# A change to a kernel

A Trainium2 kernel in Tile. Each change is traced through the code before it is run; then its result is given, and at the end why.

## The inputs

From the reference program:

~~~python
D_MODEL = 2048
BATCH = 1
SEQ = 256
DEPTH = 2
N_MIXERS = 2
N_A_LAYERS = (DEPTH + 1) // 2
N_B_LAYERS = DEPTH // 2
BRANCH_WIDTH = D_MODEL
SGU_CHUNK = 128
SGU_GROUPS = 16
SGU_GROUP_WIDTH = BRANCH_WIDTH // SGU_GROUPS
MOBA_HEADS = 16
MOBA_HEAD_DIM = BRANCH_WIDTH // MOBA_HEADS
MOBA_BLOCK = 256
MOBA_TOP_K = 3
MOBA_Q_CHUNK = 16
PLE_DIM = 256
LN_EPS = 1e-5
DEEPNORM_ALPHA = (2 * DEPTH) ** 0.25
DEEPNORM_BETA = (8 * DEPTH) ** -0.25
kernel_name = "hybrid_sgu_moba_deepnorm_ple"
_drawn_inputs = setup_inputs
def setup_inputs(seed: int = 0) -> dict:
    key = jax.random.key(seed)
    ks = jax.random.split(key, 14)
    D, W = D_MODEL, BRANCH_WIDTH
    f32 = jnp.float32
    x = jax.random.normal(ks[0], (BATCH, SEQ, D), f32)
    p = jax.random.normal(ks[1], (DEPTH, BATCH, SEQ, PLE_DIM), f32)
    w_in_a = jax.random.normal(ks[2], (N_A_LAYERS, D, 3 * W), f32) * D ** -0.5
    sgu_norm_g = 1.0 + 0.05 * jax.random.normal(ks[3], (N_A_LAYERS, W), f32)
    sgu_norm_b = 0.05 * jax.random.normal(ks[4], (N_A_LAYERS, W), f32)
    w_s = jax.random.normal(ks[5], (N_A_LAYERS, SGU_GROUPS, SGU_CHUNK, SGU_CHUNK), f32) * SGU_CHUNK ** -0.5
    b_s = 1.0 + 0.1 * jax.random.normal(ks[6], (N_A_LAYERS, SGU_GROUPS, SGU_CHUNK), f32)
    w_in_b = jax.random.normal(ks[7], (N_B_LAYERS, D, 4 * W), f32) * D ** -0.5
    w_out = jax.random.normal(ks[8], (DEPTH, W, D), f32) * (W ** -0.5 * DEEPNORM_BETA)
    ln_g = 1.0 + 0.05 * jax.random.normal(ks[9], (DEPTH, D), f32)
    ln_b = 0.05 * jax.random.normal(ks[10], (DEPTH, D), f32)
    w_ple_gate = jax.random.normal(ks[11], (DEPTH, D, D), f32) * D ** -0.5
    w_ple_proj = jax.random.normal(ks[12], (DEPTH, PLE_DIM, D), f32) * PLE_DIM ** -0.5
    return {"x": x, "p": p, "w_in_a": w_in_a, "sgu_norm_g": sgu_norm_g,
            "sgu_norm_b": sgu_norm_b, "w_s": w_s, "b_s": b_s, "w_in_b": w_in_b,
            "w_out": w_out, "ln_g": ln_g, "ln_b": ln_b,
            "w_ple_gate": w_ple_gate, "w_ple_proj": w_ple_proj}
def setup_inputs(seed=0):
    import zlib
    import numpy as np
    out = dict(_drawn_inputs(seed))
    spreads = {}
    factors = {'sgu_norm_g': 23.188, 'sgu_norm_b': 22.864, 'b_s': 5.06}
    for name, (base, spread) in spreads.items():
        noise = np.random.default_rng([zlib.crc32(name.encode()), seed]).standard_normal(out[name].shape)
        drawn = base * np.exp(spread * noise) if base else spread * noise
        out[name] = __import__('jax').numpy.asarray(drawn.astype(out[name].dtype))
    for name, factor in factors.items():
        out[name] = (out[name] * factor).astype(out[name].dtype)
    return out
~~~

## The kernel

This version passes the check below. Lines that stand in the diff are not repeated here, as marked.

~~~python
from contextlib import ExitStack
import concourse.bass as bass
import concourse.tile as tile
from concourse import mybir
from concourse._compat import with_exitstack
from concourse.masks import make_identity
F32 = mybir.dt.float32
F32R = mybir.dt.float32r
AF = mybir.ActivationFunctionType
ALU = mybir.AluOpType
P = 128
D = 2048
S = 256
KT = D // P
NM = S // P
NS = D // 512
PLE = 256
DEPTH = 2
EPS = 1e-5
ALPHA = (2 * DEPTH) ** 0.25
HD = 128
QK_SCALE = HD ** -0.5
MASKED = -3.0e38
AHEAD = 2
# ... lines 25 to 32 stand in the diff
def decoder_trunk(ctx: ExitStack, tc: tile.TileContext, xT, pT, wv_a, wu_a, wz_a, w_sT, b_s,
                  wv_b, wqkz_b, w_out, w_gate, w_proj, cols, out):
    nc = tc.nc
    consts = ctx.enter_context(tc.tile_pool(name="consts", bufs=1))
# ... lines 37 to 47 stand in the diff
        return t.rearrange("p (i s) -> p i s", i=2)
    def split(src, n="s", g=2):
        t = t4(n).rearrange("p (g h s) -> p g h s", g=g, h=2)
        src = src.rearrange("p (g s) -> p g s", g=g)
# ... lines 52 to 106 stand in the diff
    def tick():
        due = [t for t in later if t[0] <= 1]
# ... lines 109 to 152 stand in the diff
                    three(i, m, [n])
        else:
            for i in range(len(ks)):
# ... lines 156 to 161 stand in the diff
    xs = [None] * KT
    def load_x(k):
# ... lines 164 to 170 stand in the diff
            c = raw[:, i * S:(i + 1) * S]
            nc.sync.dma_start(c, xT[:, i, :])
            nc.scalar.activation(t[:, i, 0, :], c, AF.Copy)
            nc.vector.tensor_sub(t[:, i, 1, :], c, f32(t[:, i, 0, :]))
# ... lines 175 to 181 stand in the diff
        nc.sync.dma_start(raw, w_sT[:, c])
# ... lines 183 to 200 stand in the diff
    vb = [[bank("v") for _ in range(NS)] for _ in range(NM)]
    for k in range(KT):
        order = None
        if k < 2:
            order = [(m, n) for n in range(NS) for m in range(NM)]
        elif k == KT - 1:
            order = [(m, n) for m in range(NM) for n in range(NS)]
# ... lines 208 to 417 stand in the diff
        banks = [[bank("y") for _ in range(2)] for _ in range(NM)]
        for c in range(KT // 2):
# ... lines 420 to 440 stand in the diff
        mx = small.tile([P, NM], F32, name="mx")
        sm = small.tile([P, NM], F32, name="sum")
        for m in range(NM):
            nc.vector.tensor_reduce(mx[:, m:m + 1], s[:, blocks[m]], axis=mybir.AxisListType.X, op=ALU.max)
        nc.vector.tensor_scalar(mx, mx, -QK_SCALE, None, op0=ALU.mult)
        for m in range(NM):
            nc.scalar.activation(s[:, blocks[m]], s[:, blocks[m]], AF.Exp, scale=QK_SCALE,
                                 bias=mx[:, m:m + 1], accum_out=sm[:, m:m + 1])
# ... lines 449 to 455 stand in the diff
            nc.tensor.transpose(tp[:, b * P:(b + 1) * P], s[:, b * P:(b + 1) * P], ident)
        p = t4("pb").rearrange("p (h s) -> p h s", h=2)
        nc.scalar.activation(p[:, 0, w3], tp[:, w3], AF.Copy)
# ... lines 459 to 486 stand in the diff
    import concourse.bacc as bacc
    from concourse.bass_utils import run_bass_kernel_spmd
    def lay(a):
        return np.ascontiguousarray(np.asarray(a))
    def by_column(w):
        w = np.asarray(w)
        return lay(w.reshape(w.shape[0] // P, P, w.shape[1] // P, P).transpose(2, 1, 0, 3)).reshape(
            w.shape[1] // P, P, -1)
    def by_half(w):
        w = np.asarray(w)
        return lay(w.reshape(w.shape[0] // (2 * P), 2, P, 2, D // 2).transpose(3, 0, 2, 1, 4)).reshape(
            2, w.shape[0] // (2 * P), P, D)
    x, p, w_in_a, w_in_b = (np.asarray(a) for a in (x, p, w_in_a, w_in_b))
    wa, wb = w_in_a[0], w_in_b[0]
    def tiles_of(a):
        a = np.asarray(a)
        return a.reshape(-1, KT, P).transpose(2, 0, 1)
    ln_g, ln_b = np.asarray(ln_g), np.asarray(ln_b)
    vecs = np.stack([np.asarray(sgu_norm_g)[0], np.asarray(sgu_norm_b)[0], ln_g[0], ln_b[0], ln_g[1], ln_b[1]])
    arrays = {
        "xT": lay(x[0].T.reshape(KT, P, S).transpose(1, 0, 2)),
        "pT": lay(p[:, 0].transpose(0, 2, 1).reshape(DEPTH, PLE // P, P, S).transpose(0, 2, 1, 3)),
        "wv_a": lay(wa[:, D:2 * D].reshape(KT, P, D)),
        "wu_a": by_column(wa[:, :D]),
        "wz_a": by_column(wa[:, 2 * D:]),
        "w_sT": lay(np.asarray(w_s)[0].transpose(2, 0, 1).reshape(P, KT * P)),
        "b_s": lay(np.asarray(b_s)[0].reshape(-1)),
        "wv_b": by_half(wb[:, 2 * D:3 * D]),
        "wqkz_b": by_column(np.concatenate([wb[:, :2 * D], wb[:, 3 * D:]], axis=1)),
        "w_out": np.stack([by_column(w) for w in np.asarray(w_out)]),
        "w_gate": np.stack([by_column(w) for w in np.asarray(w_ple_gate)]),
        "w_proj": np.stack([by_half(w)[:, 0] for w in np.asarray(w_ple_proj)]),
        "cols": lay(tiles_of(vecs)),
    }
    nc = bacc.Bacc("TRN2", target_bir_lowering=False, num_devices=1)
    args = [nc.dram_tensor(f"in_{k}", a.shape, mybir.dt.from_np(a.dtype), kind="ExternalInput").ap()
            for k, a in arrays.items()]
    o = nc.dram_tensor("out", (D, S), F32, kind="ExternalOutput").ap()
    with tile.TileContext(nc) as tc:
        decoder_trunk(tc, *args, o)
    r = run_bass_kernel_spmd(nc, [{f"in_{k}": a for k, a in arrays.items()}], core_ids=[0])
    return lay(r.results[0]["out"].T).reshape(1, S, D)
~~~

## The check

Each version is built for the chip and then run in the instruction-level simulator with its race detector on. The run must end, and the outputs must be finite and agree with the reference within bounds. A version can fail by a data race, a semaphore race, a deadlock, NaN or inf, wrong values, a read of memory that it has not written, or a refusal by the build. The simulator fills memory that was never written with NaN and refuses most reads of bytes that still belong to an earlier tile. Tile gives a tile its slot at its first write; tiles of one tag take their slots in the order in which the code first writes them, while other ready work may be reordered; a deadlock over slots is found when the kernel is built.

## Change 1, to the kernel above

~~~diff
--- before.py
+++ after.py
@@ -25,8 +25,9 @@
 PARTS = 2
 POOL_LO = (0, 1)
 WARM = 7
-NT4 = 21
-NT2 = 18
+NT4 = 20
+NR4 = 12
+NT2 = 5
 def f32(ap):
     return ap.bitcast(F32)
 @with_exitstack
@@ -37,11 +38,14 @@
     wpool = ctx.enter_context(tc.tile_pool(name="wpool", bufs=3))
     act = ctx.enter_context(tc.tile_pool(name="act", bufs=1))
     small = ctx.enter_context(tc.tile_pool(name="small", bufs=4))
+    dram = ctx.enter_context(tc.tile_pool(name="dram", bufs=1, space=bass.MemoryType.DRAM))
     psum = ctx.enter_context(tc.tile_pool(name="psum", bufs=8, space=bass.MemoryType.PSUM))
     def t2(name):
         return act.tile([P, 512], F32, name=name, tag="t2", bufs=NT2)
     def t4(name):
         return act.tile([P, 1024], F32R, name=name, tag="t4", bufs=NT4)
+    def r4(name):
+        return act.tile([P, NM, 512], F32, name=name, tag="r4", bufs=NR4)
     def bank(name):
         return psum.tile([P, 512], F32, name=name, tag="bank", bufs=8)
     def in2(t):
@@ -52,55 +56,67 @@
         nc.scalar.activation(t[:, :, 0, :], src, AF.Copy)
         nc.vector.tensor_sub(t[:, :, 1, :], src, f32(t[:, :, 0, :]))
         return t
-    def of_two(t):
-        return [t[:, i] for i in range(2)]
-    on_pool = set()
-    chunks = [wv_a[k] for k in range(KT)] + [wu_a[f] for f in range(KT)] + [wz_a[f] for f in range(KT)]
+    def by_blocks(w):
+        return [("p (b k c) -> p k b c", dict(b=4, k=4),
+                 w[4 * n:4 * n + 4, :, 512 * c:512 * c + 512].rearrange("b p e -> p b e"))
+                for n in range(NS) for c in range(4)]
+    def flat(src):
+        return [("", {}, src.rearrange("p (b e) -> p b e", b=4))]
+    chunks = []
+    for k in range(KT):
+        chunks += flat(wv_a[k])
+    chunks += by_blocks(wu_a) + by_blocks(wz_a)
     for i in range(DEPTH):
         if i == 1:
-            chunks += [wv_b[h, c] for h in range(2) for c in range(KT // 2)]
-            chunks += [wqkz_b[j * KT + h] for h in range(KT) for j in range(2)]
-            chunks += [wqkz_b[2 * KT + f] for f in range(KT)]
-        chunks += [w_out[i, f] for f in range(KT)]
-        chunks += [w_proj[i, h] for h in range(2)]
-        on_pool.update(len(chunks) + f for f in POOL_LO)
-        chunks += [w_gate[i, f] for f in range(KT)]
+            for h in range(2):
+                for c in range(KT // 2):
+                    chunks += flat(wv_b[h, c])
+            q, k = by_blocks(wqkz_b[0:KT]), by_blocks(wqkz_b[KT:2 * KT])
+            for n in range(NS):
+                chunks += q[4 * n:4 * n + 4] + k[4 * n:4 * n + 4]
+            chunks += by_blocks(wqkz_b[2 * KT:3 * KT])
+        chunks += by_blocks(w_out[i])
+        chunks += flat(w_proj[i, 0]) + flat(w_proj[i, 1])
+        chunks += by_blocks(w_gate[i])
     ready = []
     taken = [0]
     def load_weights():
-        src = chunks[len(ready)]
+        pat, kw, src = chunks[len(ready)]
         hi = wpool.tile([P, D], F32R, name="wh", tag="wh")
         lo = wpool.tile([P, D], F32R, name="wl", tag="wl")
         parts = 4 if len(ready) < 3 else PARTS
         n = D // parts
         for i in range(parts):
             c = slice(i * n, (i + 1) * n)
+            b = slice(i * 4 // parts, (i + 1) * 4 // parts)
             raw = wpool.tile([P, D // PARTS], F32, name="wr", tag="wr", bufs=4)[:, 0:n]
-            nc.sync.dma_start(raw, src[:, c])
+            nc.sync.dma_start(raw.rearrange("p (b e) -> p b e", b=4 // parts), src[:, b])
             nc.scalar.activation(hi[:, c], raw, AF.Copy)
-            (nc.gpsimd if len(ready) in on_pool else nc.vector).tensor_sub(lo[:, c], raw, f32(hi[:, c]))
-        ready.append((hi, lo))
+            nc.vector.tensor_sub(lo[:, c], raw, f32(hi[:, c]))
+        ready.append((pat, kw, hi, lo))
     def weights(ahead=AHEAD):
         while len(ready) < min(taken[0] + 1 + ahead, len(chunks)):
             load_weights()
         taken[0] += 1
-        hl, ready[taken[0] - 1] = ready[taken[0] - 1], None
-        return hl
+        w, ready[taken[0] - 1] = ready[taken[0] - 1], None
+        return w
     ident = consts.tile([P, P], F32, name="ident")
     make_identity(nc, ident)
-    ones = consts.tile([P, P], F32R, name="ones")
-    nc.gpsimd.memset(f32(ones), 1.0)
-    avg = consts.tile([P, P], F32R, name="avg")
-    nc.gpsimd.memset(f32(avg), 1.0 / D)
     half = consts.tile([P, NM], F32, name="half")
     nc.gpsimd.memset(half, -0.5)
-    col = consts.tile([P, 6, KT], F32, name="col")
-    nc.gpsimd.dma_start(col, cols)
+    colp = consts.tile([P, P], F32, name="colp")
+    nc.gpsimd.memset(colp, 0.0)
+    nc.gpsimd.dma_start(colp[:, 0:6 * KT].rearrange("p (i k) -> p i k", i=6), cols)
+    bsp = consts.tile([P, P], F32, name="bsp")
+    nc.gpsimd.memset(bsp, 0.0)
+    nc.gpsimd.dma_start(bsp[0:KT, :], b_s.rearrange("(g t) -> g t", t=P))
     causal = consts.tile([P, 3, P], F32, name="causal")
     nc.gpsimd.memset(causal, 0.0)
     for b in (0, 2):
         nc.gpsimd.affine_select(out=causal[:, b, :], in_=causal[:, b, :], pattern=[[-1, P]],
                                 compare_op=ALU.is_ge, fill=MASKED, base=0, channel_multiplier=1)
+    bsT = consts.tile([P, KT], F32, name="bsT")
+    vecs = dram.tile([6 * KT, P], F32, name="vecs")
     later = []
     def at(units, f, *args):
         later.append([units, f, args])
@@ -109,44 +125,42 @@
         later[:] = [[n - 1, f, a] for n, f, a in later if n > 1]
         for _, f, a in due:
             f(*a)
-    def column_units(n, xs, step=KT, joined=False):
-        ps = [bank("f") for _ in range(n)]
-        ws_ = []
-        for k0 in range(0, KT, step):
-            for u in range(n):
-                if k0 == 0:
-                    ws_.append([t.rearrange("p (k c) -> p k c", k=KT) for t in weights()])
-                wh, wl = ws_[u]
-                for k in range(k0, k0 + step):
-                    lh = (ps[u][:, 0:S], wl[:, k, :], xs[k][:, 0, :])
-                    if joined:
-                        ms = [(ps[u][:, 0:S], wh[:, k, :], xs[k][:, h, :]) for h in range(2)] + [lh]
-                    else:
-                        ms = [(ps[u], wh[:, k, :], xs[k].rearrange("p h s -> p (h s)"))]
-                        ms.insert(k < KT - 1, lh)
-                    for j, m in enumerate(ms):
-                        nc.tensor.matmul(*m, start=k == 0 and j == 0,
-                                         stop=k == KT - 1 and j == len(ms) - 1, skip_group_check=True)
-                if k0 + step == KT:
-                    tick()
-        return ps
-    def halves_sum(o, ps):
-        nc.scalar.activation(o, ps[:, 0:S], AF.Copy)
-        nc.vector.tensor_add(o, o, ps[:, S:2 * S])
+    def turn_vectors():
+        tp = bank("tv")
+        nc.tensor.transpose(tp[:, 0:P], colp, ident)
+        nc.tensor.transpose(tp[:, P:2 * P], bsp, ident)
+        t = t2("tv")
+        nc.scalar.activation(t[:, 0:2 * P], tp[:, 0:2 * P], AF.Copy)
+        nc.vector.tensor_copy(bsT, t[:, P:P + KT])
+        nc.gpsimd.dma_start(vecs, t[0:6 * KT, 0:P])
+    def gain_bias(i, n):
+        t = r4("gb")
+        for j in range(2):
+            v = vecs[(2 * i + j) * KT + 4 * n:(2 * i + j) * KT + 4 * n + 4, :].rearrange("k c -> (k c)")
+            nc.gpsimd.dma_start(t[:, j, :], v.partition_broadcast(P))
+        return t
     def row_unit(banks, ks, xs, order=None):
         NN = len(banks[0])
-        wh, wl = (t.rearrange("p (k n c) -> p k n c", k=len(ks), n=NN) for t in weights())
+        pat, kw, wh, wl = weights()
+        if pat:
+            wh, wl = ([w.rearrange(pat, **kw)[:, i] for i in range(len(ks))] for w in (wh, wl))
+            wh, wl = [[w] for w in wh], [[w] for w in wl]
+        else:
+            wh, wl = ([[w.rearrange("p (k n c) -> p k n c", k=len(ks), n=NN)[:, i, n] for n in range(NN)]
+                       for i in range(len(ks))] for w in (wh, wl))
         def three(i, m, ns):
             k = ks[i]
             c = slice(m * P, (m + 1) * P)
             xh, xl = xs[k][:, 0, c], xs[k][:, 1, c]
             first, last = k == 0, k == KT - 1
+            def o(n):
+                return banks[m][n].rearrange("p (b c) -> p b c", b=4) if pat else banks[m][n]
             for n in ns:
-                nc.tensor.matmul(banks[m][n], xh, wh[:, i, n, :], start=first, stop=False)
+                nc.tensor.matmul(o(n), xh, wh[i][n], start=first, stop=False)
             for n in ns:
-                nc.tensor.matmul(banks[m][n], xl, wh[:, i, n, :], start=False, stop=False)
+                nc.tensor.matmul(o(n), xl, wh[i][n], start=False, stop=False)
             for n in ns:
-                nc.tensor.matmul(banks[m][n], xh, wl[:, i, n, :], start=False, stop=last)
+                nc.tensor.matmul(o(n), xh, wl[i][n], start=False, stop=last)
         if order:
             for m, n in order:
                 for i in range(len(ks)):
@@ -156,6 +170,21 @@
                 for m in range(NM):
                     three(i, m, range(NN))
         tick()
+    both = [(m, 0) for m in range(NM)]
+    def row_slice(xs, name="y"):
+        banks = [[bank(name)] for _ in range(NM)]
+        for c in range(4):
+            row_unit(banks, range(4 * c, 4 * c + 4), xs, both if c == 3 else None)
+        return [b[0] for b in banks]
+    def turn(xs, j, rows, n="t"):
+        tp = bank("tp")
+        for u in range(2):
+            f = 2 * j + u
+            for m in range(NM):
+                nc.tensor.transpose(tp[:, u * S + m * P:u * S + (m + 1) * P],
+                                    rows[f // 4][:, m, (f % 4) * P:(f % 4 + 1) * P], ident)
+        t = split(tp, n)
+        xs[2 * j:2 * j + 2] = [t[:, u] for u in range(2)]
     warm = bank("warm")
     for _ in range(WARM):
         nc.tensor.matmul(warm[:, 0:P], ident, ident, start=True, stop=True)
@@ -164,7 +193,8 @@
         raw = t2("xr")
         if k:
             nc.sync.dma_start(in2(raw), xT[:, k:k + 2, :])
-            xs[k:k + 2] = of_two(split(raw, "x"))
+            t = split(raw, "x")
+            xs[k:k + 2] = [t[:, u] for u in range(2)]
             return
         t = t4("x").rearrange("p (k h s) -> p k h s", k=2, h=2)
         for i in range(2):
@@ -175,7 +205,7 @@
             xs[i] = t[:, i]
             if i == 0:
                 load_weights()
-    ws, bs, q4 = [None] * 4, [None] * 4, [None] * 4
+    ws = [None] * 4
     def load_mixing(j):
         raw = t2("wsr")
         c = slice(j * 512, (j + 1) * 512)
@@ -183,18 +213,6 @@
         nc.gpsimd.affine_select(out=raw, in_=raw, pattern=[[0, 4], [1, P]], compare_op=ALU.is_ge,
                                 fill=0.0, base=0, channel_multiplier=-1)
         ws[j] = split(raw, "ws", 4)
-        bs[j] = t2("bs")
-        nc.sync.dma_start(bs[j], b_s[c].partition_broadcast(P))
-    def mixing_bias(j):
-        rp = bank("rs")
-        rp4 = rp.rearrange("p (g t) -> p g t", g=4)
-        nc.tensor.matmul(rp4, ones, ws[j][:, :, 0, :], start=True, stop=False)
-        nc.tensor.matmul(rp4, ones, ws[j][:, :, 1, :], start=False, stop=True)
-        q4[j] = t2("q4")
-        for i in range(4):
-            c = slice(i * P, (i + 1) * P)
-            nc.vector.scalar_tensor_tensor(q4[j][:, c], rp[:, c], col[:, 1, 4 * j + i:4 * j + i + 1],
-                                           bs[j][:, c], op0=ALU.mult, op1=ALU.add)
     load_x(0)
     for j in range(4):
         at(5 + 2 * j, load_mixing, j)
@@ -208,210 +226,172 @@
         row_unit(vb, (k,), xs, order)
         if k % 2 == 0 and k + 2 < KT:
             load_x(k + 2)
-    v = [[None] * NS for _ in range(NM)]
-    vst = small.tile([P, NM, NS, 6], F32, name="vst")
-    vmv = small.tile([P, NM, 2], F32, name="vmv")
-    vs = [[None] * NS for _ in range(NM)]
+    v = [r4("v") for n in range(NS)]
+    vst = small.tile([P, NM, NS, 6], F32, name="vst", bufs=1)
+    vmv = small.tile([P, NM, 2], F32, name="vmv", bufs=1)
     for m in range(NM):
         for n in range(NS):
-            v[m][n] = t2("v")
-            nc.scalar.activation(v[m][n], vb[m][n], AF.Gelu_apprx_tanh)
-            nc.vector.bn_stats(vst[:, m, n, :], v[m][n])
+            nc.scalar.activation(v[n][:, m, :], vb[m][n], AF.Gelu_apprx_tanh)
+            nc.vector.bn_stats(vst[:, m, n, :], v[n][:, m, :])
         nc.vector.bn_aggr(vmv[:, m, :], vst[:, m])
-    vrs = small.tile([P, NM], F32, name="vrs")
+    vrs = small.tile([P, NM], F32, name="vrs", bufs=1)
     nc.vector.tensor_scalar(vrs, vmv[:, :, 1], EPS, None, op0=ALU.add)
     nc.gpsimd.tensor_tensor(vrs, vrs, half, op=ALU.pow)
+    def normalise(r, gb, m, mean, rstd):
+        o = r[:, m, :]
+        nc.vector.scalar_tensor_tensor(o, o, mean, gb[:, 0, :], op0=ALU.subtract, op1=ALU.mult)
+        nc.vector.scalar_tensor_tensor(o, o, rstd, gb[:, 1, :], op0=ALU.mult, op1=ALU.add)
+    vs = [None] * (KT // 2)
     def norm_v(n):
         for m in range(NM):
-            nc.vector.tensor_scalar(v[m][n], v[m][n], vmv[:, m, 0:1], vrs[:, m:m + 1],
-                                    op0=ALU.subtract, op1=ALU.mult)
-            vs[m][n] = split(v[m][n], "vn", 1)[:, 0]
-    us = [None] * (KT // 2)
-    def spatial(f):
-        s = t2("s")
+            normalise(v[n], vgb[n], m, vmv[:, m, 0:1], vrs[:, m:m + 1])
         for i in range(2):
-            g = 2 * f + i
-            sp = bank("sp").rearrange("p (m h t) -> p m h t", m=NM, h=2)
+            t = t4("vs").rearrange("p (h m c) -> p h m c", h=2, m=NM)
+            src = v[n][:, :, i * 256:(i + 1) * 256]
+            nc.scalar.activation(t[:, 0], src, AF.Copy)
+            nc.vector.tensor_sub(t[:, 1], src, f32(t[:, 0]))
+            vs[2 * n + i] = t
+    us = [None] * NS
+    def spatial(j):
+        sp = bank("sp").rearrange("p (g m c) -> p g m c", g=2, m=NM)
+        for i in range(2):
+            g = 2 * j + i
             w = ws[g // 4][:, g % 4]
-            for m in range(NM):
-                vh, vl = (vs[m][g // 4][:, j, (g % 4) * P:(g % 4 + 1) * P] for j in range(2))
-                nc.tensor.matmul(sp[:, m], vh, w, start=True, stop=False, skip_group_check=True)
-                nc.tensor.matmul(sp[:, m, 0, :], vl, w[:, 0, :], start=False, stop=True,
-                                 skip_group_check=True)
-            q = q4[g // 4][:, (g % 4) * P:(g % 4 + 1) * P]
-            o = s[:, i * S:(i + 1) * S].rearrange("p (m t) -> p m t", m=NM)
-            nc.vector.scalar_tensor_tensor(o, sp[:, :, 0, :], col[:, 0, g:g + 1],
-                                           q[:, None, :].to_broadcast([P, NM, P]), op0=ALU.mult, op1=ALU.add)
-            nc.vector.scalar_tensor_tensor(o, sp[:, :, 1, :], col[:, 0, g:g + 1], o,
-                                           op0=ALU.mult, op1=ALU.add)
-        nc.vector.tensor_mul(us[f], us[f], s)
-    def feature_pairs(emit, xs, n=KT // 2, step=KT):
-        for j in range(n):
-            t = t2("fp")
-            first = column_units(2, xs, step) if step < KT and j == 0 else []
+            vh, vl = (vs[j][:, h, :, i * P:(i + 1) * P] for h in range(2))
+            for a, (wt, vt) in enumerate(((w[:, 0, :], vh), (w[:, 0, :], vl), (w[:, 1, :], vh))):
+                nc.tensor.matmul(sp[:, i], wt, vt, start=a == 0, stop=a == 2, skip_group_check=True)
+        for i in range(2):
+            g = 2 * j + i
+            o = us[g // 4][:, :, (g % 4) * P:(g % 4 + 1) * P]
+            nc.vector.scalar_tensor_tensor(o, sp[:, i], bsT[:, g:g + 1], o, op0=ALU.add, op1=ALU.mult)
+    vgb = [None] * NS
+    at(1, turn_vectors)
+    for n in range(NS):
+        at(1, lambda n: vgb.__setitem__(n, gain_bias(0, n)), n)
+        at(2 * n + 3, norm_v, n)
+    for j in range(KT // 2):
+        at(2 * j + 7, spatial, j)
+    for n in range(NS):
+        y = row_slice(xs, "u")
+        us[n] = r4("u")
+        for m in range(NM):
+            nc.scalar.activation(us[n][:, m, :], y[m], AF.Gelu_apprx_tanh)
+    def gated(o, xs):
+        br = [None] * KT
+        for n in range(NS):
+            y = row_slice(xs, "z")
+            for m in range(NM):
+                t = t2("sz")
+                nc.scalar.activation(t, y[m], AF.Silu)
+                nc.vector.tensor_mul(o[n][:, m, :], o[n][:, m, :], t)
             for i in range(2):
-                halves_sum(t[:, i * S:(i + 1) * S], first[i] if first else column_units(1, xs)[0])
-            emit(j, t)
+                at(1 + i, turn, br, 2 * n + i, o, "b")
+        return br
+    R = [None] * NS
+    def rows_of_x(n):
+        R[n] = r4("r")
+        raw = [t2("xq") for _ in range(2)]
+        for i in range(2):
+            nc.sync.dma_start(in2(raw[i]), xT[:, 4 * n + 2 * i:4 * n + 2 * i + 2, :])
+        for m in range(NM):
+            tp = bank("tx")
+            for f in range(4):
+                nc.tensor.transpose(tp[:, f * P:(f + 1) * P],
+                                    raw[f // 2][:, (f % 2) * S + m * P:(f % 2) * S + (m + 1) * P], ident)
+            nc.scalar.activation(R[n][:, m, :], tp, AF.Copy)
     for n in range(NS):
-        at(2 * n + 1, norm_v, n)
-        at(2 * n + 2, mixing_bias, n)
-    for f in range(KT // 2):
-        at(2 * f + 5, spatial, f)
-    def gelu_u(j, t):
-        nc.scalar.activation(t, t, AF.Gelu_apprx_tanh)
-        us[j] = t
-    feature_pairs(gelu_u, xs)
-    def gated(o):
-        br = []
-        def emit(j, t):
-            nc.scalar.activation(t, t, AF.Silu)
-            nc.vector.tensor_mul(t, t, o[j])
-            br.extend(of_two(split(t, "b")))
-        feature_pairs(emit, xs)
-        return br
-    br = gated(us)
-    def after(i, br, R):
+        at(4 * n + 4, rows_of_x, n)
+    br = gated(us, xs)
+    def after(i, br):
         ps_ = t2("pr")
         nc.sync.dma_start(in2(ps_), pT[i])
-        pk = of_two(split(ps_, "p"))
-        acc = t2("acc")
-        sd, sq = acc[:, 0:S], acc[:, S:2 * S]
-        def rows(f):
-            return R[f // 2][:, (f % 2) * S:(f % 2 + 1) * S]
-        acc0 = t2("acc0")
-        c0 = acc0[:, 0:S]
-        shift = acc0[:, S:2 * S]
-        H = KT // 2
-        def square(f, q):
-            nc.scalar.activation(q, rows(f), AF.Square)
-        def gather(f):
-            if f == 0:
-                square(f, sq)
-                nc.vector.tensor_copy(sd, rows(0))
-            else:
-                q = t2("q")[:, 0:S]
-                square(f, q)
-                nc.vector.tensor_add(sd, sd, rows(f))
-                nc.vector.tensor_add(sq, sq, q)
-        first = column_units(2, br, 8)
-        for f in range(H):
-            ps = first[f] if f < 2 else column_units(1, br)[0]
-            r = rows(f)
-            nc.vector.scalar_tensor_tensor(r, r, ALPHA, ps[:, 0:S], op0=ALU.mult, op1=ALU.add)
-            nc.vector.tensor_add(r, r, ps[:, S:2 * S])
-            if f == 1:
-                nc.vector.tensor_add(c0, rows(0), rows(1))
-            elif f:
-                nc.vector.tensor_add(c0, c0, rows(f))
-        ch = t4("ch")
-        nc.scalar.activation(ch[:, 0:S], c0, AF.Copy)
-        nc.vector.tensor_sub(ch[:, S:2 * S], c0, f32(ch[:, 0:S]))
-        for f in range(H, KT):
-            last = f == KT - 1
-            ps = column_units(1, br, joined=last)[0]
-            if f == H:
-                cb = bank("cb")
-                nc.tensor.matmul(cb[:, 0:S], avg, ch[:, 0:S], start=True, stop=False)
-                nc.tensor.matmul(cb[:, 0:S], avg, ch[:, S:2 * S], start=False, stop=True)
-                nc.scalar.activation(shift, cb[:, 0:S], AF.Copy, scale=2.0)
-            r = rows(f)
-            if f == H:
-                nc.vector.scalar_tensor_tensor(r, r, ALPHA, shift, op0=ALU.mult, op1=ALU.subtract)
-            nc.vector.tensor_add(r, r, ps[:, 0:S])
-            if not last:
-                nc.vector.tensor_add(r, r, ps[:, S:2 * S])
-                n = rows(f + 1)
-                nc.vector.scalar_tensor_tensor(n, n, ALPHA, shift, op0=ALU.mult, op1=ALU.subtract)
-                for o in ([f - H, f] if f < KT - 2 else [f - H, H - 1, f]):
-                    if o < H:
-                        nc.vector.tensor_sub(rows(o), rows(o), shift)
-                    gather(o)
-        q = t2("q")[:, 0:S]
-        square(KT - 1, q)
-        st, rb = bank("st"), bank("rb")
-        nc.tensor.matmul(st, f32(avg), acc, start=True, stop=False, skip_group_check=True)
-        nc.tensor.matmul(st[:, 0:S], f32(avg), rows(KT - 1), start=False, stop=False, skip_group_check=True)
-        nc.tensor.matmul(st[:, S:2 * S], f32(avg), q, start=False, stop=True, skip_group_check=True)
-        mv = t2("mv")
-        mu, var = mv[:, 0:S], mv[:, S:2 * S]
-        nc.scalar.activation(mu, st[:, 0:S], AF.Copy)
-        nc.scalar.activation(var, mu, AF.Square)
-        nc.vector.scalar_tensor_tensor(var, st[:, S:2 * S], EPS, var, op0=ALU.add, op1=ALU.subtract)
-        rv = small.tile([P, NM], F32, name="rv")
-        diag = t2("diag")[:, 0:S]
-        for m in range(NM):
-            c = slice(m * P, (m + 1) * P)
-            nc.vector.scalar_tensor_tensor(diag[:, c], var[:, c], 1.0, ident, op0=ALU.mult, op1=ALU.mult,
-                                           accum_out=rv[:, m:m + 1])
-        nc.vector.tensor_scalar(rv, rv, EPS, None, op0=ALU.max)
-        nc.gpsimd.tensor_tensor(rv, rv, half, op=ALU.pow)
-        for m in range(NM):
-            nc.vector.tensor_scalar(diag[:, m * P:(m + 1) * P], ident, rv[:, m:m + 1], None, op0=ALU.mult)
+        pk = split(ps_, "p")
+        st = small.tile([P, NM, NS, 6], F32, name="st")
+        mv = small.tile([P, NM, 2], F32, name="mv")
+        rs = small.tile([P, NM], F32, name="rs")
+        gb = [None] * NS
+        for n in range(NS):
+            at(2 + 3 * n, lambda n: gb.__setitem__(n, gain_bias(1 + i, n)), n)
+        for n in range(NS):
+            y = row_slice(br)
+            for m in range(NM):
+                r = R[n][:, m, :]
+                nc.vector.scalar_tensor_tensor(r, r, ALPHA, y[m], op0=ALU.mult, op1=ALU.add)
+                nc.vector.bn_stats(st[:, m, n, :], r)
+        for m in range(NM):
+            nc.vector.bn_aggr(mv[:, m, :], st[:, m])
+        nc.vector.tensor_scalar(rs, mv[:, :, 1], EPS, None, op0=ALU.add)
+        nc.gpsimd.tensor_tensor(rs, rs, half, op=ALU.pow)
         pp = []
         wp = []
-        def embed(j):
-            if j % 4 == 0:
-                wp[:] = [t.rearrange("p (k c) -> p k c", k=2) for t in weights(1 + j // 4)]
-            wh, wl = wp
+        def embed(n, m):
+            if m == 0:
+                pp.append(r4("pp"))
+                if n % 2 == 0:
+                    wp[:] = [t.rearrange("p (k n c) -> p k n c", k=2, n=2) for t in weights(1 + n // 2)[2:]]
             ps = bank("pp")
-            for u in range(2):
-                o = ps[:, u * S:(u + 1) * S]
-                c = slice(((2 * j + u) % 8) * P, ((2 * j + u) % 8 + 1) * P)
-                for k in range(2):
-                    nc.tensor.matmul(o, wh[:, k, c], pk[k][:, 0, :], start=k == 0, stop=False)
-                    nc.tensor.matmul(o, wh[:, k, c], pk[k][:, 1, :], start=False, stop=False)
-                    nc.tensor.matmul(o, wl[:, k, c], pk[k][:, 0, :], start=False, stop=k == 1)
-            pp.append(t2("pp"))
-            nc.scalar.activation(pp[j], ps, AF.Copy)
-        for j in range(5):
-            embed(j)
-        nc.tensor.matmul(rb[:, 0:S], f32(ones), diag, start=True, stop=True)
-        rstd = rb[:, 0:S]
-        gcol, bcol = col[:, 2 + 2 * i], col[:, 3 + 2 * i]
-        xn = []
-        def norm_pair(j):
-            r2 = in2(R[j])
-            nc.vector.tensor_sub(r2, r2, mu[:, None, :].to_broadcast([P, 2, S]))
-            t = t4("xn").rearrange("p (g h s) -> p g h s", g=2, h=2)
-            for u in range(2):
-                k = 2 * j + u
-                g, b = gcol[:, k:k + 1], bcol[:, k:k + 1]
-                nc.vector.scalar_tensor_tensor(r2[:, u, :], r2[:, u, :], g, rstd, op0=ALU.mult, op1=ALU.mult)
-                nc.scalar.activation(t[:, u, 0, :], r2[:, u, :], AF.Identity, bias=b)
-                nc.vector.scalar_tensor_tensor(t[:, u, 1, :], r2[:, u, :], b, f32(t[:, u, 0, :]),
-                                               op0=ALU.add, op1=ALU.subtract)
-            xn.extend(of_two(t))
-        for j in range(KT // 2):
-            norm_pair(j)
-            if len(pp) < KT // 2:
-                embed(len(pp))
-        xo = []
-        def emit(j, t):
-            nc.scalar.activation(t, t, AF.Sigmoid)
-            nc.vector.tensor_mul(t, t, pp[j])
-            for u in range(2):
-                finish(2 * j + u, t[:, u * S:(u + 1) * S])
-            if i < DEPTH - 1:
-                xo.extend(of_two(split(R[j], "x2")))
-        def finish(f, t):
-            r = rows(f)
-            nc.vector.scalar_tensor_tensor(r, r, bcol[:, f:f + 1], t, op0=ALU.add, op1=ALU.add)
-            if i == DEPTH - 1:
-                nc.sync.dma_start(out[f * P:(f + 1) * P, :], r)
-        if i < DEPTH - 1:
-            feature_pairs(emit, xn, step=4)
-            return xo
-        feature_pairs(emit, xn, KT // 2 - 1, 4)
-        for f in (KT - 2, KT - 1):
-            ps = column_units(1, xn, joined=True)[0][:, 0:S]
-            t = t2("sg")[:, 0:S]
-            nc.scalar.activation(t, ps, AF.Sigmoid)
-            nc.vector.tensor_mul(t, t, pp[f // 2][:, (f % 2) * S:(f % 2 + 1) * S])
-            finish(f, t)
-    x0 = [t2("x0") for _ in range(KT // 2)]
-    for j in range(KT // 2):
-        nc.sync.dma_start(in2(x0[j]), xT[:, 2 * j:2 * j + 2, :])
-    xs = after(0, br, x0)
+            c = slice(m * P, (m + 1) * P)
+            for k in range(2):
+                xh, xl = pk[:, k, 0, c], pk[:, k, 1, c]
+                nc.tensor.matmul(ps, xh, wp[0][:, k, n % 2, :], start=k == 0, stop=False)
+                nc.tensor.matmul(ps, xl, wp[0][:, k, n % 2, :], start=False, stop=False)
+                nc.tensor.matmul(ps, xh, wp[1][:, k, n % 2, :], start=False, stop=k == 1)
+            nc.scalar.activation(pp[n][:, m, :], ps, AF.Copy)
+        xn = [None] * KT
+        def norm_slice(n):
+            for m in range(NM):
+                normalise(R[n], gb[n], m, mv[:, m, 0:1], rs[:, m:m + 1])
+        units = [(n, m) for n in range(NS) for m in range(NM)]
+        for u in units[:5]:
+            embed(*u)
+        for n in range(2):
+            norm_slice(n)
+            turn(xn, 2 * n, R, "xn")
+            turn(xn, 2 * n + 1, R, "xn")
+            if n == 0:
+                for u in units[5:]:
+                    embed(*u)
+        def rest(n):
+            norm_slice(n)
+            turn(xn, 2 * n, R, "xn")
+            turn(xn, 2 * n + 1, R, "xn")
+        at(1, rest, 2)
+        at(2, rest, 3)
+        xo = [None] * KT
+        for n in range(NS):
+            y = row_slice(xn, "g")
+            last = i == DEPTH - 1
+            for m in range(NM):
+                parts = 2 if last and n == NS - 1 else 1
+                w = 512 // parts
+                t = t2("sg")
+                for h in range(parts):
+                    c = slice(h * w, (h + 1) * w)
+                    r = R[n][:, m, c]
+                    nc.scalar.activation(t[:, c], y[m][:, c], AF.Sigmoid)
+                    nc.vector.tensor_mul(t[:, c], t[:, c], pp[n][:, m, c])
+                    nc.vector.tensor_add(r, r, t[:, c])
+            for h in range(2):
+                if not last:
+                    at(1 + h, turn, xo, 2 * n + h, R, "x2")
+                elif n < NS - 1:
+                    at(1 + h, store, 2 * n + h)
+                else:
+                    store(2 * n + h)
+        return xo
+    def store(j):
+        tp = bank("to")
+        for u in range(2):
+            f = 2 * j + u
+            for m in range(NM):
+                nc.tensor.transpose(tp[:, u * S + m * P:u * S + (m + 1) * P],
+                                    R[f // 4][:, m, (f % 4) * P:(f % 4 + 1) * P], ident)
+        t = t2("o")
+        nc.scalar.activation(t, tp, AF.Copy)
+        for u in range(2):
+            f = 2 * j + u
+            nc.sync.dma_start(out[f * P:(f + 1) * P, :], t[:, u * S:(u + 1) * S])
+    xs = after(0, br)
     vk = [[None] * NS for _ in range(NM)]
     order = [(m, n) for m in range(NM) for n in range(2)]
     for h in range(2):
@@ -420,21 +400,28 @@
             row_unit(banks, (2 * c, 2 * c + 1), xs, order if c == KT // 2 - 1 else None)
         for m, n in order:
             vk[m][2 * h + n] = split(banks[m][n], "vk", 1)[:, 0]
-    oT = [None] * (KT // 2)
+    o = [None] * NS
     blocks = (slice(0, P), slice(P, 3 * P))
     w3 = slice(0, 3 * P)
+    def head(h, q, k):
+        c = slice((h % 4) * HD, (h % 4 + 1) * HD)
+        tp = bank("tq")
+        for j, r in enumerate((q, k)):
+            for m in range(NM):
+                nc.tensor.transpose(tp[:, j * S + m * P:j * S + (m + 1) * P], r[:, m, c], ident)
+        at(1, scores, h, split(tp, "qk"))
     def scores(h, qk):
         qh, ql = qk[:, 0, 0, :], qk[:, 0, 1, :]
         kh, kl = qk[:, 1, 0, :], qk[:, 1, 1, :]
         c0, c1 = slice(0, P), slice(P, S)
         sc = bank("sc")
-        o = sc.rearrange("p (a b) -> p a b", b=P)[:, 0:4:3, :]
-        nc.tensor.matmul(o, qh[:, c0], qk[:, 1, :, c0], start=True, stop=False, skip_group_check=True)
+        t = sc.rearrange("p (a b) -> p a b", b=P)[:, 0:4:3, :]
+        nc.tensor.matmul(t, qh[:, c0], qk[:, 1, :, c0], start=True, stop=False, skip_group_check=True)
         nc.tensor.matmul(sc[:, c0], ql[:, c0], kh[:, c0], start=False, stop=True, skip_group_check=True)
-        o = sc[:, blocks[1]]
-        nc.tensor.matmul(o, qh[:, c1], kh, start=True, stop=False, skip_group_check=True)
-        nc.tensor.matmul(o, qh[:, c1], kl, start=False, stop=False, skip_group_check=True)
-        nc.tensor.matmul(o, ql[:, c1], kh, start=False, stop=True, skip_group_check=True)
+        t = sc[:, blocks[1]]
+        nc.tensor.matmul(t, qh[:, c1], kh, start=True, stop=False, skip_group_check=True)
+        nc.tensor.matmul(t, qh[:, c1], kl, start=False, stop=False, skip_group_check=True)
+        nc.tensor.matmul(t, ql[:, c1], kh, start=False, stop=True, skip_group_check=True)
         s = t2("sm")
         nc.vector.tensor_add(s[:, w3], sc[:, w3], causal.rearrange("p a b -> p (a b)"))
         nc.vector.tensor_add(s[:, c0], s[:, c0], sc[:, 3 * P:4 * P])
@@ -449,7 +436,7 @@
         nc.vector.reciprocal(sm, sm)
         for m in range(NM):
             nc.vector.tensor_scalar(s[:, blocks[m]], s[:, blocks[m]], sm[:, m:m + 1], None, op0=ALU.mult)
-        at(2, probs, h, s)
+        at(1, probs, h, s)
     def probs(h, s):
         tp = bank("pt")
         for b in range(3):
@@ -459,28 +446,27 @@
         nc.vector.tensor_sub(p[:, 1, w3], tp[:, w3], f32(p[:, 0, w3]))
         at(1, values, h, p)
     def values(h, p):
-        ov = bank("ov")
+        ov = bank("ov").rearrange("p (a c) -> p a c", c=P)
         hc = slice((h % 4) * HD, (h % 4 + 1) * HD)
-        c0, c1 = slice(0, S), slice(2 * P, 3 * P)
-        steps = ((0, c0, 0, p[:, 0, c0]), (0, c0, 0, p[:, 1, c0]), (0, c0, 1, p[:, 0, c0]),
-                 (1, slice(P, 3 * P), 0, p[:, :, c1]), (1, slice(P, S), 1, p[:, 0, c1]))
-        for j, (m, n, a, b) in enumerate(steps):
-            nc.tensor.matmul(ov[:, n], vk[m][h // 4][:, a, hc], b, start=j == 0, stop=j == 4,
-                             skip_group_check=True)
-        if h % 2 == 0:
-            oT[h // 2] = t2("o")
-        o = oT[h // 2][:, (h % 2) * S:(h % 2 + 1) * S]
-        nc.scalar.activation(o, ov[:, 0:S], AF.Copy)
-        nc.vector.tensor_add(o[:, P:S], o[:, P:S], ov[:, S:3 * P])
-    def head(h, t):
-        at(1, scores, h, split(t, "qk"))
-    for h in range(KT):
-        t = t2("qk")
-        for j in range(2):
-            halves_sum(t[:, j * S:(j + 1) * S], column_units(1, xs)[0])
-        head(h, t)
-    br = gated(oT)
-    after(1, br, x0)
+        for m, bs in ((0, (0,)), (1, (1, 2))):
+            steps = [(b, x, y) for b in bs for x, y in ((0, 0), (0, 1), (1, 0))]
+            for a, (b, x, y) in enumerate(steps):
+                nc.tensor.matmul(ov[:, m], p[:, x, b * P:(b + 1) * P], vk[b // 2][h // 4][:, y, hc],
+                                 start=a == 0, stop=a == len(steps) - 1, skip_group_check=True)
+        if h % 4 == 0:
+            o[h // 4] = r4("o")
+        nc.scalar.activation(o[h // 4][:, :, hc], ov[:, 0:NM], AF.Copy)
+    for n in range(NS):
+        rows = []
+        for _ in range(2):
+            y = row_slice(xs, "qk")
+            rows.append(r4("qk"))
+            for m in range(NM):
+                nc.scalar.activation(rows[-1][:, m, :], y[m], AF.Copy)
+        for h in range(4):
+            at(1 + 2 * h, head, 4 * n + h, *rows)
+    br = gated(o, xs)
+    after(1, br)
 def kernel(x, p, w_in_a, sgu_norm_g, sgu_norm_b, w_s, b_s, w_in_b, w_out, ln_g, ln_b,
            w_ple_gate, w_ple_proj):
     import numpy as np
~~~

### Trace

1. Hunks in order.
- Constants: `NT4` 20, new `NR4` 12, `NT2` 5.
- Pools: a DRAM pool; tag `r4`, `[P, 2, 512]` fp32, 4 KiB.
- Weights: `by_blocks`/`flat` chunks, 3-D DMA views into `wr`, all `lo` on VectorE; new `colp`, `bsp`, `bsT`, DRAM `vecs`.
- `column_units` removed; `turn_vectors`, `gain_bias`, patterned `row_unit`.
- `row_slice` (2 banks, 4 ticks) and `turn` (1 bank, one `t4`).
- `load_x` inlines `of_two`; `bs`, `q4`, `mixing_bias` removed.
- Layer 0 and `after` rewritten with tokens on partitions; `R`, `gb`, `pp`, `store`.
- Attention: `head` transposes q and k, `probs` after 1 tick, `values` writes token rows into `o`.

2. Does a block chunk hold what `row_unit` reads? `by_column` gives `[f, p, (k c)]`. Chunk (n, c) takes f = 4n..4n+3 and e = 512c..512c+511, that is k = 4c..4c+3. The tile is `(b k c)`, viewed `p k b c`; `[:, i]` is `[128, 4, 128]`, matched by `o(n)` as `p b c`, 512 columns, one bank. `row_slice` passes `range(4 * c, 4 * c + 4)`. With `parts` 4 each DMA takes one b (512 floats), with 2 it takes two (1024). Consumption per layer matches the list: 16 wv, 16 wu, 16 wz, 16 out, 2 proj, 16 gate; then 16 wv_b, q and k slices alternating, z. `w_proj[i, h]` is `(k, 1024)`, read as `k=2, n=2` at `n % 2`. Layouts agree.

3. Are gains and biases right? `colp[p, (i k)]` transposed gives row 16i + k, and `vecs` takes rows 0..95. `gain_bias(i, n)` reads rows `(2 * i + j) * KT + 4 * n` onward, four rows: i=0 the SGU pair, 1 and 2 the layer norms; the last read is rows 92..95. `bsp[g, t]` transposed gives `bsT[t, g]`. Both inputs are fully memset, so the transposes meet no unwritten bytes. The write and the reads of `vecs` are all GpSimd DMAs, and the Trainium skill, "DMA: Bandwidth & Descriptors", says the same queue does not order them. What orders them is `vecs = dram.tile(...)`: a pool tile, whose readers Tile makes depend on its writer. `at(1, turn_vectors)` is queued before the four `gain_bias` entries, so the write is traced first.

4. Tick schedule, layer 0, counting from the u phase. `us[n]` is written after tick 4n+4. `norm_v` runs at 3, 5, 7, 9. `spatial(j)` runs at 2j+7 and needs `vs[j]` and `us[j // 2]`: j=0 at 7 (`us[0]` after 4), j=2 at 11 (after 8), j=4 at 15 (after 12), j=6 at 19 (after 16), j=7 at 21. `gated` multiplies `us[0]` after 20 (its spatials at 7, 9) and `us[3]` after 32. `rows_of_x` runs at 20, 24, 28, 32, before `after`. The last `turn` of `br` falls at 33 and 34; unit c=3, which reads `br[12..15]`, follows tick 35. No entry is `None` when read.

5. Schedule in `after` and attention. `gb[n]` loads at ticks 2, 5, 8, 11 of 16. `rest(2)` and `rest(3)` fire after units c=0 and c=1, before c=2 reads `xn[8]`. `xo[12..15]` are filled at ticks 1, 2 of the vk loop and first read at c=6. Heads run at 1, 3, 5, 7, scores one later, probs two, values at 4, 6, 8, 10. For n=3 those are ticks of `gated`, which reads `o[3]` after tick 16; `o[2]` ends at its tick 2. The stores for n=2 fire in slice 3 and those for n=3 are called directly, so all 16 row blocks of `out` are written.

6. Arithmetic. `normalise` gives ((o − mean)·g)·rstd + b. `spatial`: `w_sT` is `[s, g, t]`, so `sp[t, m, c]` sums over s, then `(sp + bsT[:, g]) * us`; `vs[j]` covers features 256j onward, group 2j+i. In `values`, blocks 0, 1, 2 of `p` are (q0,k0), (q1,k0), (q1,k1), and `b // 2` gives key tiles 0, 0, 1. The bias once added in `finish` now sits in `normalise`, and `R` carries into layer 1 in place. These formulas hold together; the reference's forward code is not printed.

7. Two groups in one bank? The Trainium skill, "PSUM — Partial Sum Buffer", says a first matmul clears the written-bits of the bank but keeps the data. In `spatial` group i=0 stops at `a == 2` before i=1 starts; in `values` m=0 finishes its three steps before m=1. Matmuls complete in program order, and nothing adds later to the first region. The transposes write disjoint columns, each once. `split(tp)` reads one bank from ScalarE then VectorE, and the subtraction depends on the copy's output. Each new VectorE instruction has one PSUM input at most; GpSimd and DMA touch none.

8. Slots.
- `r4`: v 4 + gb 4 + `us[0]` = 9 at tick 4, with v freeing from tick 3. In `after`, R 4 + gb 4 + three `pp` = 11; `pp[3]` follows `norm_slice(0)`. Attention holds R 4, o up to 4, qk up to 3, since the second new qk tile comes after tick 8 and the old pair ends at 7: 11 of 12.
- `t4`: xs 8 + ws 4 + vs 6 = 18 at tick 7; `spatial(0)` frees one, `norm_v(3)` adds two: 19 of 20. Attention holds xs 8 + vk 8 + one `qk` + one `pb` = 18.
- `t2`: two `xq` and two `sz` at most together, 4 of 5.
- Banks: the 8 v banks drain through Gelu without needing another bank; later 4 + 1 in the vk loop at most, or 2 plus short-lived ones.
- `wh`/`wl`, 3 slots: `weights(1)` at n=0 holds proj0, proj1 with the last out chunk; `weights(2)` at n=2 holds proj1 and two gate chunks, the second of them in proj0's slot, whose readers `embed(0..1, m)` were traced earlier.
Every wait points backward in the trace.

9. SBUF bytes per partition. `t4` 81,920; `r4` 49,152; `t2` 10,240; `wh`+`wl` 49,152; `wr` 4 × 4,096 = 16,384; subtotal 206,848. With tiles rounded to 32 bytes per partition: consts 512 + 32 + 512 + 512 + 1,536 + 64 = 3,168; small 192 + 32 + 32 + 768 + 128 + 128 + 128 + 128 = 1,536. Total 211,552. The Trainium skill, "SBUF — State Buffer", gives about 208 KiB, leaving about 1,200. The limit is approximate; rounding to 128 bytes would give 213,760 and overflow.

10. Weighing. No certain fault was found. The possible ones, by order met: a build refusal for space, closed by about 1,200 bytes on the 32-byte count; then the DRAM round trip, the riskiest new access, `nc.gpsimd.dma_start(t[:, j, :], v.partition_broadcast(P))`, closed by `vecs = dram.tile([6 * KT, P], F32, name="vecs")`. The forecast is a pass, with a refusal by the build as the main alternative.

Verdict before the run: it passes the check (chance of passing: 66 in 100).

### Result

The version passed the check. It also gave the right result on a Trainium2 chip.

## Why change 1 passed

A near version deadlocked:

~~~text
DeadlockException: Deadlock detected!
Tile tv_270 (needed by I-271, InstMatmult from kernel.py::130) is waiting for a slot of tag 'bank' of pool 'psum' (bufs=8); all of that tag's slots are held by v_129, v_130, v_131, v_132, v_133, v_134, v_135, v_136.
Tile wh_361 (needed by I-365, InstActivation from kernel.py::94) is waiting for a slot of tag 'wh' (without tag= or offset=, a tile's tag is its name) of pool 'wpool' (bufs=3); all of that tag's slots are held by wh_236, wh_282, wh_316.
[cut]
~~~

From that version to this one:

~~~diff
--- before.py
+++ after.py
@@ -215,10 +215,6 @@
         ws[j] = split(raw, "ws", 4)
     load_x(0)
-    at(3, turn_vectors)
     for j in range(4):
         at(5 + 2 * j, load_mixing, j)
-    vgb = [None] * NS
-    for n in range(NS):
-        at(12 + n, lambda n: vgb.__setitem__(n, gain_bias(0, n)), n)
     vb = [[bank("v") for _ in range(NS)] for _ in range(NM)]
     for k in range(KT):
@@ -269,8 +265,11 @@
             o = us[g // 4][:, :, (g % 4) * P:(g % 4 + 1) * P]
             nc.vector.scalar_tensor_tensor(o, sp[:, i], bsT[:, g:g + 1], o, op0=ALU.add, op1=ALU.mult)
+    vgb = [None] * NS
+    at(1, turn_vectors)
     for n in range(NS):
-        at(2 * n + 1, norm_v, n)
+        at(1, lambda n: vgb.__setitem__(n, gain_bias(0, n)), n)
+        at(2 * n + 3, norm_v, n)
     for j in range(KT // 2):
-        at(2 * j + 6, spatial, j)
+        at(2 * j + 7, spatial, j)
     for n in range(NS):
         y = row_slice(xs, "u")
~~~

The tightest place is the `bank` tag, `bufs=8`. `vb = [[bank("v") ...` holds 2 × 4 = 8 banks from k = 0 until the Gelu reads after k = 15, so a bank asked for by anything that `tick()` fires in that loop cannot be given before those reads. Here only `load_mixing` fires there, and it takes none. `at(1, turn_vectors)` is queued after the `Gelu_apprx_tanh` reads of `vb`, so `bank("tv")` waits only on work traced earlier.

The near version had `at(3, turn_vectors)`, which fires at the end of unit k = 2. The message shows the result: `tv_270` waits for a slot held by `v_129` to `v_136`.

The rule that closes the cycle comes from the check: tiles of one tag are first written in code order. The likely path is that `t2("tv")` is written only after the transposes, and `t2("xr")` of `load_x(4)` queues behind it. Then `xs[4]` never arrives and the v banks never finish. The second line fits this: `wh_236`, `wh_282` and `wh_316` are likely chunks 4, 5 and 6, unread, with `wh_361` waiting. The message is cut and does not name the `t2` link.

A slot deadlock is found at build and gives no program. Moving `turn_vectors` alone, without the `vgb`, `norm_v` and `spatial` shifts: not run.

The trace in hindsight. The forecast was right. Step 8 decided it, with "the 8 v banks drain through Gelu without needing another bank", but it never listed what ticks fire inside the v loop, and step 10 ranked space and `vecs` above this risk.

Two `r4` counts in step 8 are too high. "9 at tick 4": `v[0]` and `vgb[0]` are last read at tick 3, so 3 + 3 + 1 = 7. "11 of 12" in attention: the peak is 10 (R 4, o 3, qk 3, or 4, 4, 2).

Step 3 assumed tracking of the DRAM tile, step 6 lacked the reference's forward code, step 9 guessed the rounding. The result settles all three: no race was reported, values agree, the space fits.

To carry over. When a change adds a deferred helper that takes a PSUM tile, count the tick at which it fires and check that it does not fall inside a loop whose open accumulators hold every slot of that tag. Check also which later tiles of the helper's other tags queue behind it.
